# A change to a kernel

A Trainium2 kernel in Tile. Each change is traced through the code before it is run; then its result is given, and at the end why.

## The inputs

From the reference program:

~~~python
D_MODEL = 1024
BATCH = 1
SEQ = 1024
DEPTH = 2
N_MIXERS = 2
RWKV_HEAD = 64
RWKV_HEADS = D_MODEL // RWKV_HEAD
DECAY_LORA = 64
AAA_LORA = 64
MV_LORA = 32
GATE_LORA = 160
GN_EPS = 64e-5
N_RWKV_BRANCHES = 6
ATT_HEADS = 16
QK_HEAD = 64
V_HEAD = 64
Q_LORA = 256
KV_LORA = 128
IDX_HEADS = 8
IDX_DIM = 64
TOPK_MAX = 256
Q_BLOCK = 128
DSA_IN = Q_LORA + KV_LORA + IDX_DIM + IDX_HEADS
REL_BUCKETS = 32
REL_MAX_DIST = 128
D_FF = 2816
CONV_W = 3
DN_ALPHA = (2 * DEPTH) ** 0.25
DN_BETA = (8 * DEPTH) ** -0.25
LN_EPS = 1e-5
kernel_name = "hybrid_rwkv7_dsa_convffn_deepnorm"
~~~

The reference program's inputs, by name, type and shape:

~~~text
x: float32 [1, 1024, 1024]
ln_g: float32 [2, 2, 1024]
ln_b: float32 [2, 2, 1024]
rwkv_mix: float32 [1, 6, 1024]
rwkv_w_rkv: float32 [1, 3, 1024, 1024]
rwkv_w0: float32 [1, 1024]
rwkv_w1: float32 [1, 1024, 64]
rwkv_w2: float32 [1, 64, 1024]
rwkv_a0: float32 [1, 1024]
rwkv_a1: float32 [1, 1024, 64]
rwkv_a2: float32 [1, 64, 1024]
rwkv_v0: float32 [0, 1024]
rwkv_v1: float32 [0, 1024, 32]
rwkv_v2: float32 [0, 32, 1024]
rwkv_g1: float32 [1, 1024, 160]
rwkv_g2: float32 [1, 160, 1024]
rwkv_k_k: float32 [1, 1024]
rwkv_k_a: float32 [1, 1024]
rwkv_r_k: float32 [1, 16, 64]
rwkv_lnx_g: float32 [1, 1024]
rwkv_lnx_b: float32 [1, 1024]
rwkv_w_o: float32 [1, 1024, 1024]
dsa_w_in: float32 [1, 1024, 456]
dsa_q_norm_g: float32 [1, 256]
dsa_kv_norm_g: float32 [1, 128]
dsa_w_uq: float32 [1, 256, 1024]
dsa_w_uk: float32 [1, 16, 64, 128]
dsa_w_uv: float32 [1, 16, 128, 64]
dsa_w_qidx: float32 [1, 256, 512]
dsa_kidx_g: float32 [1, 64]
dsa_kidx_b: float32 [1, 64]
dsa_w_o: float32 [1, 1024, 1024]
rel_bias: float32 [32, 16]
ffn_w_up: float32 [2, 1024, 5632]
ffn_conv_w: float32 [2, 3, 5632]
ffn_conv_b: float32 [2, 5632]
ffn_w_down: float32 [2, 2816, 1024]
~~~

## The kernel

This version passes the check below. Parts that the changes do not touch are left out, as marked.

~~~python
import math
from contextlib import ExitStack, nullcontext
import concourse.bass as bass
import concourse.tile as tile
from concourse import mybir
F32 = mybir.dt.float32
F32R = mybir.dt.float32r
BF16 = mybir.dt.bfloat16
AF = mybir.ActivationFunctionType
ALU = mybir.AluOpType
AX = mybir.AxisListType
D = 1024
T = 1024
KT = 8
E05 = math.exp(-0.5)
ALPHA = 4.0 ** 0.25
LN_EPS = 1e-5
GN_EPS = 64e-5
F_FF = 2816
NF = F_FF // 128
V_MIX, V_W0, V_A0, V_KK, V_KA, V_RK = 0, 48, 56, 64, 72, 80
V_CW, V_CB = 88, 88 + 2 * 3 * 44
V_END = V_CB + 2 * 44
B_LG, B_LB, B_LN = 0, 1, 2
class Ctx:
    pass
class Rows:
    def __init__(self, pool, name):
        self.tiles = [pool.tile([128, D], F32, name=f"{name}_{i}") for i in range(8)]
    def __getitem__(self, idx):
        r, c = idx if isinstance(idx, tuple) else (idx, slice(None))
        return self.tiles[r.start // 128][:, c]
def f32(ap):
    return ap.bitcast(F32)
def split(k, raw, hi, lo, hi_eng="a", lo_eng="p"):
    nc = k.nc
    if hi_eng == "a":
        nc.scalar.copy(hi, raw)
    elif hi_eng == "v":
        nc.vector.tensor_copy(hi, raw)
    else:
        nc.gpsimd.tensor_scalar(hi, raw, 1.0, 0.0, ALU.mult, ALU.add)
    eng = nc.vector if lo_eng == "v" else nc.gpsimd
    eng.tensor_tensor(lo, raw, f32(hi), ALU.subtract)
def mm3(k, ps, lhs, rhs, start, stop, **kw):
    mm = k.nc.tensor.matmul
    mm(ps, lhs[0], rhs[0], start=start, stop=False, **kw)
    mm(ps, lhs[0], rhs[1], start=False, stop=False, **kw)
    mm(ps, lhs[1], rhs[0], start=False, stop=stop, **kw)
def rstd_of(k, pool, var, n, eps, scale=1.0, tag="rs"):
    nc = k.nc
    ve = pool.tile([128, n], F32, name="ve", tag=tag + "v", bufs=2)
    nc.vector.tensor_scalar(ve, var, scale, eps, ALU.mult, ALU.add)
    rs = pool.tile([128, n], F32, name="rs", tag=tag + "r", bufs=2)
    nc.gpsimd.tensor_tensor(rs, ve, k.mhalf[:, :n], ALU.pow)
    return rs
def layer_norm_rows(k, pool, res, g, b, out, eng="pp", sums=None, junk=None):
    nc = k.nc
    def tiny(name, n=1):
        return pool.tile([128, n], F32, name=name, tag=name, bufs=2)
# ... lines 61 to 84 left out
def load_rows(k, pool, idx, tag, bufs):
    t = pool.tile([128, D], F32, name=f"row{idx}", tag=tag, bufs=bufs)
    k.nc.sync.dma_start(t, k.bvec[idx : idx + 1, :].to_broadcast([128, D]))
    return t
def wsplit(k, u, ap, n=512, lo_eng="v", raw=None):
    raw = (raw or u)("wr")[:, :n]
    lo, hi = u("wl", F32R)[:, :n], u("wh", F32R)[:, :n]
    k.nc.sync.dma_start(raw, ap)
    split(k, raw, hi, lo, "a", lo_eng)
    return hi, lo
def out_z(k, acc, Z, z, g):
    zt = [z(tt, g) for tt in range(4)]
    for i in range(4):
        pt = acc("zt")
        for tt in range(4):
            k.nc.tensor.transpose(pt[:, tt * 128 : (tt + 1) * 128], zt[tt][:, i * 128 : (i + 1) * 128], k.ident)
        split(k, pt, Z[:, 0, i], Z[:, 1, i], "a", "v")
    return Z
def residual(k, r, src, row, ch, ps):
    k.nc.sync.dma_start(r, src[row : row + 128, ch * 512 : (ch + 1) * 512])
    k.nc.vector.scalar_tensor_tensor(r, r, ALPHA, ps, ALU.mult, ALU.add)
def norm_store(k, pool, r, lnw, dst, row, eng="pp", **kw):
    layer_norm_rows(k, pool, r, *lnw, r, eng, **kw)
    for ch in range(2):
        k.nc.sync.dma_start(dst[row : row + 128, ch * 512 : (ch + 1) * 512], r[ch])
# ... lines 110 to 113 left out
        for kt in range(KT):
# ... lines 115 to 119 left out
        for tt in range(4):
# ... lines 121 to 125 left out
    for tt in range(4):
# ... lines 127 to 130 left out
    def w_of(kt, ch, u, lo_eng):
        return wsplit(k, u, w_ap[kt * 128 : (kt + 1) * 128, ch * 512 : (ch + 1) * 512], lo_eng=lo_eng, raw=raw)
    def part(tt, ch, kt, w):
        Zk = Z[kt // 4][:, :, kt % 4, tt * 128 : tt * 128 + 128]
        mm3(k, a[tt, ch], (Zk[:, 0], Zk[:, 1]), w, kt == 0, kt == KT - 1)
    late, order = {}, [(kt, 1) for kt in range(4)] + [(kt, ch) for ch in range(2) for kt in range(4, KT)]
    order = order[12 - nlate :]
    for tt in range(4):
        a[tt, 0] = acc("wo")
    for kt in range(4):
        w = w_of(kt, 0, u, CFG[("d" if raw is None else "") + "wl"][kt])
        for tt in range(4):
# ... lines 143 to 147 left out
        for tt in pair:
            a[tt, 1] = acc1("wo")
        for kt in range(4):
# ... lines 151 to 155 left out
    for tt in range(4):
# ... lines 157 to 163 left out
def run(gen, n=1 << 30):
    for _ in range(n):
        if next(gen, gen) is gen:
            return
def interleave(main, n, *sides):
    done = [0] * len(sides)
    for i, _ in enumerate(main):
        for j, (side, m) in enumerate(sides):
            want = min(m, -(-m * (i + 1) // n))
            run(side, want - done[j])
            done[j] = want
    for side, m in sides:
        run(side)
def chain(*gens):
    for g in gens:
        yield from g
def once(f, *args):
    f(*args)
    yield
PHASE = 1024
SKEW = 576
class Even:
    def __init__(self, tc, name, first=False, **kw):
        self.parts, self.first, self.odd = [], first, {}
        for n in ("odd", ""):
            cm = tc.tile_pool(name=name + n, bufs=1, reuse_waits="tile", **kw)
            self.parts.append((cm, cm.__enter__()))
    def tile(self, shape, dtype, name, tag=None, bufs=1):
        n = mybir.dt.size(dtype)
        for x in shape[1:]:
            n *= x
        kw = dict(name=name, tag=tag, bufs=bufs) if tag else dict(name=name)
        if n % PHASE == 0 and tag not in self.odd:
            return self.parts[1][1].tile(shape, dtype, **kw)
        key = tag or name
        self.odd[key] = max(self.odd.get(key, 0), -(-n // 32) * 32 * bufs)
        return self.parts[0][1].tile(shape, dtype, **kw)
    def close(self):
        rest = (SKEW * self.first - sum(self.odd.values())) % PHASE
        if rest:
            self.parts[0][1].tile([128, rest // 4], F32, name="rest")
        for cm, _ in reversed(self.parts):
            cm.__exit__(None, None, None)
class Pools:
    def __init__(self, tc):
        self.tc, self.open = tc, {}
    def add(self, name, **kw):
        return Even(self.tc, name, **kw)
    def psum(self, name, **kw):
        cm = self.tc.tile_pool(name=name, bufs=1, reuse_waits="tile", space=bass.MemoryType.PSUM, **kw)
        pool = cm.__enter__()
        self.open[id(pool)] = cm
        return pool
    def close(self, *pools):
        for p in pools:
            if isinstance(p, Even):
                p.close()
            else:
                self.open.pop(id(p)).__exit__(None, None, None)
CFG = {'order': 'k0 r0 a0 A0 v0 l0 x0 d0 b0 i0 x1 l1 w0 W0 r1 d1', 'da': 'p', 'db': 'p', 'kk': 'p', 'uv': 'a', 'go': 'v', 'gz': 'p', 'wr': 'pppv', 'wk': 'vp', 'wv': 'pv', 'xl': 'ppp', 'xp': 'vppppppp', 'p1': 'q0 w q5 i4 t1 at i5', 'n1': 27, 'n2a': 26, 'n2b': 19, 'n3': 20, 'n4': 12, 'qp': 2, 'lag': 2, 'cm': 'pppp', 'phc': 'aaaa', 'olc': 'a', 'qm': 'av', 'quq': 'p', 'quk': 'v', 'sh': 16, 'tc': 'a', 'kve': 'a', 'cB': 'a', 'cU': 'a', 'cY': 'a', 'cV': 'aaaa', 'cR': 'aaaa', 'cT': 'a', 'cM': 'a', 'cUV': 'v', 'sq': 'a', 'kkE': 'a', 'pfl': 'n', 'l2': 'v', 'l1': 'v', 'wo0': 'vppvppvp', 'wl': 'ppvv', 'wl2': 'v', 'wl3': 'vv', 'gz2': 'v', 'yq': 'a', 'pfo': 0, 'pf0': 0, 'pf1': 1, 'pf2': 2, 'dwo0': 'pppppppp', 'dwl': 'vvvv', 'dwl2': 'v', 'dwl3': 'vv', 'tke': 'av', 'rt': 'f2 l0 z f0 f1 p0 p2 l1 f3 p1 p3 p4 l2 l4 l5 l3', 'dt': 'l0 a z l1 p0 p4 p2 p3 p1 l5 l2 l3 l4', 'eT1': 'pvpvvvpv', 'eT3': 'pvpvpppv', 'fs0': 'x0 x1 y1 y0 x2 y2 x3 y3 r0 r1 u0 r3 u3 r2 u4 u6 u2 u7 u5 u1', 'fs1': 'x0 y0 x1 x3 y1 x2 y2 r0 u0 y3 r1 r2 u1 r3 u3 u4 u2 u5 u6 u7', 'eT2': 'vvvvvvvv', 'e22': 'vvvvvvvv', 'eR': 'vvvvvvvv', 'tkp': 'vv', 'kvs': 1, 'ln0': 'pp', 'ln1': 'vv', 'ln2': 'pppppppv', 'ln3': 'pppppppv', 'ln4': ['pp', 'pp'], 'gl': 2, 'ga': '0g1g', 'dl0': 'pppppvppp'}
CP = lambda k, n: k.nc.vector.tensor_copy if n == "v" else k.nc.scalar.copy
def rwkv(k, src, dst):
    nc, tc = k.nc, k.tc
    E = lambda n: nc.vector if CFG[n] == "v" else nc.gpsimd
    pools = Pools(tc)
    P_, M_ = pools.add("rw", first=True, side="left"), pools.add("rwm", side="left")
    PS = pools.psum("rwps")
    DR = k.dram
    zs = Rows(DR, "zs")
    gsc = DR.tile([2, 160, 512], F32, name="gsc")
    def u(name, dt=F32):
        return P_.tile([128, 512], dt, name=name, tag="u", bufs=k.NU)
    def t(name, dt=F32):
        return M_.tile([128, 512], dt, name=name, tag="t", bufs=5)
    def w4(name, shape):
        return P_.tile(shape, F32, name=name, tag="w", bufs=1)
    def acc(name):
        return PS.tile([128, 512], F32, name=name, tag="acc", bufs=4)
    def mi(name):
        return PS.tile([128, 512], F32, name=name, tag="mi", bufs=1)
    def ud(name):
        return PS.tile([128, 512], F32, name=name, tag="ud", bufs=1)
    def stp(name):
        return PS.tile([128, 512], F32, name=name, tag="st", bufs=2)
    maskA = M_.tile([128, 128], F32, name="maskA")
    nc.sync.dma_start(maskA, k.c_maskA)
    selB = M_.tile([40, 4, 128], F32R, name="selB")
# ... lines 251 to 253 left out
    bsel = M_.tile([128, 2], F32, name="bsel")
    nc.sync.dma_start(bsel, k.c_bsel)
    smask = M_.tile([128, 512], F32, name="smask")
    nc.vector.memset(smask, 1.0)
    nc.vector.memset(smask.rearrange("p (c i) -> p c i", i=64)[:, :, 0:1], 0.0)
    omka = M_.tile([128, 8], F32, name="omka")
    nc.vector.tensor_scalar(omka, k.vec[:, V_KA : V_KA + 8], -1.0, 1.0, ALU.mult, ALU.add)
    omm = M_.tile([128, 48], F32, name="omm")
    nc.vector.tensor_scalar(omm, k.vec[:, V_MIX : V_MIX + 48], -1.0, 1.0, ALU.mult, ALU.add)
    SB = [M_.tile([128, 4, 2, 64], F32, name=f"S{g}") for g in range(2)]
    for z in SB:
        nc.gpsimd.memset(z, 0.0)
    wa2 = M_.tile([128, 1024], F32, name="wa2")
    nc.sync.dma_start(wa2[:64], k.w_w2[:64])
    nc.sync.dma_start(wa2[64:], k.w_a2[64:])
    halo = M_.tile([128, 8], F32, name="halo")
# ... lines 270 to 272 left out
    def load_x(hf):
        xT = P_.tile([128, 8, 513], F32, name="xT", tag="xT", bufs=1)
        nc.vector.tensor_copy(xT[:, :, 0:1], halo[:, :, None])
        for tt in range(4):
            for g in range(2):
# ... lines 278 to 281 left out
                for i in range(4):
                    nc.tensor.transpose(pt[:, i * 128 : (i + 1) * 128], xr[:, i * 128 : (i + 1) * 128], k.ident)
                o = xT[:, 4 * g : 4 * g + 4, 1 + 128 * tt : 129 + 128 * tt]
                iv = pt.rearrange("p (a b) -> p a b", a=4)
# ... lines 286 to 292 left out
    def mixed(hf, kt, n, eng):
        xT = st[hf]["xT"]
        xm, lo, hi = t("xm"), u("xml", F32R), u("xmh", F32R)
        c = V_MIX + 8 * n + kt
        nc.scalar.activation(xm, xT[:, kt, 1:513], AF.Copy, scale=omm[:, c - V_MIX : c - V_MIX + 1])
        nc.vector.scalar_tensor_tensor(xm, xT[:, kt, 0:512], k.vec[:, c : c + 1], xm, ALU.mult, ALU.add)
        split(k, xm, hi, lo, "a", eng)
        return hi, lo
    def wtile(ap, n=512, lo_eng="v"):
        return wsplit(k, u, ap, n, lo_eng, raw)
    def raw(name):
        return P_.tile([128, 512], F32, name=name, tag="raw", bufs=3)
    def lora1(hf):
        xT = st[hf]["xT"]
        a = [acc("la") for _ in range(4)]
        for kt in range(KT):
            xx = t("xx")
            nc.vector.tensor_tensor(xx, xT[:, kt, 0:512], xT[:, kt, 1:513], ALU.subtract)
            w = raw("wl1")[:, :288]
            nc.sync.dma_start(w, k.w_l1[kt * 128 : (kt + 1) * 128, :])
# ... lines 313 to 319 left out
            for b, n, c0, c1, p0 in ((0, 3, 0, 64, 0), (1, 4, 64, 128, 64), (2, 5, 128, 256, 0), (3, 5, 256, 288, 96)):
                nc.tensor.matmul(
                    a[b][p0 : p0 + c1 - c0], w[:, c0:c1], xm[n], start=kt == 0, stop=kt == KT - 1
                )
        h = M_.tile([128, 512], F32, name="h", tag="h", bufs=1)
# ... lines 325 to 334 left out
    PF = [CFG['pf0'], CFG['pf1'], CFG['pf2']]
    kept = {}
    def pair(key, make, again):
        if key in kept:
            hi, lo = u(key[0] + "h", F32R), u(key[0] + "l", F32R)
            for i, x in enumerate((hi, lo)):
                nc.sync.dma_start(f32(x), kept[key][i])
            return hi, lo
        hi, lo = make()
        if again:
            kept[key] = DR.tile([2, 128, 512], F32, name="kept_" + "_".join(map(str, key)))
            for i, x in enumerate((hi, lo)):
                (nc.scalar, nc.sync)[i].dma_start(kept[key][i], f32(x))
        return hi, lo
    def operands(hf, n, g, kt):
        def w():
            return wtile(
                k.w_rkv[n, kt * 128 : (kt + 1) * 128, g * 512 : (g + 1) * 512],
                lo_eng=(p_ := CFG[("wr", "wk", "wv")[n]])[kt % len(p_)],
            )
        return (
            pair(("w", n, g, kt), w, hf == 0),
            pair(("xm", hf, n, kt), lambda: mixed(hf, kt, n, CFG["xp"][kt]), g == 0),
        )
    def prefetch(hf, n, g, m):
        for kt in range(m):
            ahead[hf, n, g, kt] = operands(hf, n, g, kt)
    def proj(hf, n, g, token_major):
        a = [acc("pa") for _ in range(4)]
        for kt in range(KT):
            w, xm = ahead.pop((hf, n, g, kt), None) or operands(hf, n, g, kt)
            f, e = kt == 0, kt == KT - 1
            for m in range(4):
                sl = slice(m * 128, (m + 1) * 128)
                if token_major:
                    mm3(k, a[m], (xm[0][:, sl], xm[1][:, sl]), w, f, e)
                else:
                    mm3(k, a[m], (w[0][:, sl], w[1][:, sl]), xm, f, e)
        return a
    def vproj(hf, g):
        a = proj(hf, 2, g, True)
        if g == 0 and CFG["pfl"] == "n":
            prefetch(hf, 0, 1, PF[0])
        v = un[hf, g]["v"] = []
        for tt in range(4):
            v.append(M_.tile([128, 512], F32, name="v", tag="v", bufs=4))
            CP(k, CFG["cV"][tt])(v[tt], a[tt])
    def slot(ap, x):
        return ap.rearrange("p (c x i) -> p c x i", x=2, i=64)[:, :, x, :]
    def v2(ap):
        return ap.rearrange("p (c i) -> p c i", i=64)
    def lora2(hf, g):
        h_ = st[hf]
        AR = P_.tile([128, 4, 1024], F32, name="AR", tag="AR", bufs=2)
        BK = P_.tile([128, 4, 1024], F32, name="BK", tag="BK", bufs=1)
        s = un[hf, g] = dict(AR=AR, BK=BK)
        for i in range(4):
            p = 4 * g + i
            for o, q, v0 in ((v2(BK[:, i, :512]), slice(0, 64), V_W0), (slot(AR[:, i], 0), slice(64, 128), V_A0)):
                ps = acc("l2")
                nc.tensor.matmul(ps, wa2[q, 128 * p : 128 * p + 128], h_["h"][q], start=True, stop=True)
                s["last"] = nc.scalar.activation(o, v2(ps), AF.Sigmoid, bias=k.vec[:, v0 + p : v0 + p + 1])
    inverted = []
    def decays(hf, g):
        s = un[hf, g]
        AR, BK = s["AR"], s["BK"]
        PC = M_.tile([128, 4, 8], F32, name="PC", tag="PC", bufs=2)
        s.update(PC=PC)
# ... lines 403 to 419 left out
    def head_sums(ps, src_, i):
        for tt in range(4):
            nc.tensor.matmul(
                ps[:, tt, 2 * i : 2 * i + 2], src_[:, tt * 128 : (tt + 1) * 128], bsel, start=True, stop=True
            )
    def kproj(hf, g):
        s = un[hf, g]
        AR, BK = s["AR"], s["BK"]
# ... lines 428 to 448 left out
        rn = M_.tile([128, 4, 8], F32, name="rn", tag="rn", bufs=1)
# ... lines 450 to 452 left out
        for tt in range(4):
            nc.tensor.transpose(rt[:, tt * 128 : (tt + 1) * 128], rn[:, tt], k.ident)
        rnb = M_.tile([40, 512], F32R, name="rnb", tag="rnb", bufs=1)
# ... lines 456 to 462 left out
    def bonus(hf, g):
        s = un[hf, g]
        AR, BK = s["AR"], s["BK"]
        bon = M_.tile([128, 4, 8], F32, name="bon", tag="bon", bufs=2)
# ... lines 467 to 478 left out
    def rproj(hf, g):
        AR = un[hf, g]["AR"]
        a = proj(hf, 0, g, False)
        prefetch(hf, 1, g, PF[1])
        for i in range(4):
            CP(k, CFG["cR"][i])(slot(AR[:, i], 1), v2(a[i]))
    def prep(hf, g, half):
        s = un[hf, g]
        AR, BK = s["AR"], s["BK"]
        if half == 0:
            s["MA"], s["B"] = [], []
        for c in range(4 * half, 4 * half + 4):
            cs = slice(128 * c, 128 * c + 128)
            if c % 4 == 0:
                MA = M_.tile([128, 4, 8, 128], F32, name="MA", tag="MA", bufs=2)
# ... lines 494 to 504 left out
            B = M_.tile([128, 4, 128], F32, name="B", tag="B", bufs=8)
            ps = ud("bps").rearrange("p (a i) -> p a i", a=4)
            for i in range(4):
                nc.tensor.transpose(ps[:, i], BK[:, i, cs], k.ident)
            CP(k, CFG["cB"])(B, ps)
            s["B"].append(B)
    def invert(hf, g):
        s = un[hf, g]
        Ln = [m.rearrange("p c a i -> p (c a) i") for m in s["MA"]]
        Lt = P_.tile([128, 32, 32], F32, name="Lt", tag="Lt", bufs=1)
        for sub in range(2):
            for b in range(2):
                q = slice(64 * sub + 32 * b, 64 * sub + 32 * b + 32)
                nc.vector.transpose(
                    Lt[q], Ln[sub][64 + 32 * b : 96 + 32 * b, :, 32 * b : 32 * b + 32].rearrange("p n i -> p i n")
                )
        tmp = M_.tile([128, 256], F32, name="ltmp")
        for j in range(1, 31):
            n = 31 - j
            tv = tmp[:, : n * j].rearrange("p (n j) -> p n j", j=j)
            nc.vector.tensor_tensor(
                tv,
                Lt[:, j + 1 :, j : j + 1].to_broadcast([128, n, j]),
                Lt[:, j : j + 1, :j].to_broadcast([128, n, j]),
                ALU.mult,
            )
            nc.vector.tensor_tensor(Lt[:, j + 1 :, :j], Lt[:, j + 1 :, :j], tv, ALU.add)
        nc.vector.memset(Lt.rearrange("p a b -> p (a b)")[:, 0:1024:33], 1.0)
        for sub in range(2):
            L = Ln[sub]
            TX = w4("TX", [128, 32, 32])
# ... lines 536 to 538 left out
            for b in range(2):
                q = slice(64 + 32 * b, 96 + 32 * b)
                tr = nc.vector.transpose(
                    L[q, :, 32 * b : 32 * b + 32].rearrange("p n i -> p i n"),
# ... lines 543 to 546 left out
            for o in (0, 16):
                ps = (mi if o else ud)("xps").rearrange("p (n i) -> p n i", i=32)
                for n in range(16):
                    nc.tensor.matmul(ps[96:, n], L[64:96, o + n, 32:64], TX[64:96, o + n], start=True, stop=True)
                CP(k, CFG["cT"])(TX[96:, o : o + 16], ps[96:])
            for o in (0, 16):
                ps = (mi if o else ud)("tps").rearrange("p (n i) -> p n i", i=32)
                for n in range(16):
                    nc.tensor.matmul(ps[64:96, n], TX[96:, o + n], L[96:, o + n, 32:64], start=True, stop=True)
                CP(k, CFG["cM"])(L[64:96, o : o + 16, 32:64], ps[64:96])
    def uv_fill(hf, g, c):
        s = un[hf, g]
        if c == 0:
            s["UV"] = []
            s["lgb"] = [M_.tile([128, 512], F32, name=n, tag=n, bufs=1) for n in ("lg", "lb")]
            for j, z in ((B_LG, 0), (B_LB, 1)):
                nc.sync.dma_start(
                    s["lgb"][z], k.bvec[j : j + 1, 512 * g : 512 * g + 512].to_broadcast([128, 512])
                )
        q, tt = c % 2, c // 2
        UV = M_.tile([128, 8, 64], F32, name="UV", tag="UV", bufs=2)
        v = s["v"][tt]
        v3 = v.rearrange("p (a v) -> p a v", v=64)
        (nc.scalar.copy(UV[:64], v3[64 * q : 64 * q + 64]) if CFG["uv"] == "a" else E("uv").tensor_scalar(UV[:64], v3[64 * q : 64 * q + 64], 1.0, 0.0, ALU.mult, ALU.add))
        nc.gpsimd.memset(UV[64:], 0.0)
        if q == 1:
            nc.gpsimd.tensor_tensor(v3, v3, s["bon"][:, tt, :, None].to_broadcast([128, 8, 64]), ALU.mult)
            nc.gpsimd.tensor_tensor(v, v, s["lgb"][1], ALU.add)
        return UV
    def wkv(hf, g, c):
        s = un[hf, g]
        MA, B, AR = s["MA"][c // 4][:, c % 4], s["B"][c], s["AR"]
        q, tt = c % 2, c // 2
        if q == 0:
            s["y"] = M_.tile([128, 512], F32, name="y", tag="y", bufs=2)
        S = SB[g]
        UV = s["UV"].pop(0) if c else uv_fill(hf, g, 0)
        sp = stp("sps").rearrange("p (a v) -> p a v", v=64)
        for i in range(8):
            m = 128 if i == 0 else 64
            nc.tensor.matmul(sp[:m, i], MA[:, i, :m], UV[:, i], start=i == 0, stop=False, skip_group_check=True)
        for i in range(4):
            nc.tensor.matmul(
                sp[:, 2 * i : 2 * i + 2], AR[:, i, 128 * c : 128 * c + 128], S[:, i], start=False, stop=i == 3,
                skip_group_check=True,
            )
        if c < 7:
            s["UV"].append(uv_fill(hf, g, c + 1))
        U0 = M_.tile([128, 8, 64], F32, name="U0", tag="U0", bufs=1)
        CP(k, CFG["cU"])(U0[64:], sp[:64])
        ups = PS.tile([128, 8, 64], F32, name="ups", tag="ud", bufs=1)
        for i in range(8):
            nc.tensor.matmul(ups[64:, i], MA[64:, i, :64], U0[64:, i], start=True, stop=True)
        CP(k, CFG["cUV"])(UV[64:], ups[64:])
        dps = PS.tile([128, 4, 64], F32, name="dps", tag="ud", bufs=1)
        for i in range(4):
            for h in range(2):
                hs = slice(64 * h, 64 * h + 64)
                nc.tensor.matmul(dps[hs, i], B[:, i, hs], UV[:, 2 * i + h], start=True, stop=True)
        for h in range(2):
            hs = slice(64 * h, 64 * h + 64)
            nc.vector.tensor_tensor(S[hs, :, h], S[hs, :, h], dps[hs], ALU.add)
            last = nc.vector.tensor_tensor(
                S[hs, :, h], S[hs, :, h], s["PC"][hs, :, c : c + 1].to_broadcast([64, 4, 64]), ALU.mult
            )
        for i in range(8):
            r0 = 64 if i == 0 else 0
            nc.tensor.matmul(
                sp[64:, i], MA[r0:, i, 64:], UV[r0:, i], start=False, stop=True, skip_group_check=True
            )
        CP(k, CFG["cY"])(s["y"][64 * q : 64 * q + 64], sp[64:].rearrange("p a v -> p (a v)"))
        if c >= 2 and q == 0:
            gnorm_out(hf, g, tt - 1, last)
        if q == 1:
            gnorm(hf, g, tt)
        if c == 7:
            gnorm_out(hf, g, 3, None)
    def gnorm(hf, g, tt):
# ... lines 625 to 627 left out
        mu = M_.tile([128, 8], F32, name="mu", tag="gnm", bufs=3)
        nc.vector.tensor_reduce(mu, y3, AX.X, ALU.add)
        nc.vector.tensor_scalar(mu, mu, -1.0 / 64, None, ALU.mult)
        nc.vector.tensor_tensor(y3, y3, mu[:, :, None].to_broadcast([128, 8, 64]), ALU.add)
        sq = M_.tile([128, 512], F32, name="ysq", tag="tg", bufs=1)
        if CFG["yq"] == "a":
# ... lines 634 to 636 left out
        vs = M_.tile([128, 8], F32, name="vs", tag="gvs", bufs=3)
        nc.vector.tensor_reduce(vs, sq.rearrange("p (a v) -> p a v", v=64), AX.X, ALU.add)
        s["gn"] = y, rstd_of(k, M_, vs, 8, GN_EPS, 1.0 / 64, tag="gn")
    def gnorm_out(hf, g, tt, after):
        s = un[hf, g]
        y, rs = s["gn"]
        y3 = y.rearrange("p (a v) -> p a v", v=64)
        z = s["v"][tt]
        with tc.issue_after(after.ins) if after is not None else nullcontext():
            nc.vector.tensor_tensor(y3, y3, rs[:, :, None].to_broadcast([128, 8, 64]), ALU.mult)
            E("go").tensor_tensor(y, y, s["lgb"][0], ALU.mult)
            E("gz").tensor_tensor(z, z, y, ALU.add)
        row = (hf * 4 + tt) * 128
        nc.sync.dma_start(zs[row : row + 128, 512 * g : 512 * g + 512], z)
    def post(hf):
        gl, gh = u("gl", F32R), u("gh", F32R)
        gr = raw("gr")
        nc.sync.dma_start(gr, gsc[hf, 0:128])
        split(k, gr, gh, gl, "a", "v")
        gr, gs = raw("gr"), u("gs", F32R)
        for j in range(4):
            nc.sync.dma_start(gr[32 * j : 32 * j + 32], gsc[hf, 128:160])
        nc.scalar.copy(gs, gr)
        nc.vector.tensor_tensor(gs[32:64], gr[32:64], f32(gs[32:64]), ALU.subtract)
        nc.vector.tensor_tensor(gs[96:], gr[96:], f32(gs[96:]), ALU.subtract)
        g2 = {}
        def z(tt, g, acc=acc):
            if g not in g2:
# ... lines 665 to 667 left out
                nc.scalar.copy(g2s, g2r)
                nc.vector.tensor_tensor(g2s[64:], g2r[64:], f32(g2s[64:]), ALU.subtract)
                g2[g] = g2h, g2l, g2s
            g2h, g2l, g2s = g2[g]
            zt = u("zt")
            row = (hf * 4 + tt) * 128
            tsl = slice(tt * 128, tt * 128 + 128)
            nc.sync.dma_start(zt, zs[row : row + 128, g * 512 : (g + 1) * 512])
            gp = acc("gp")
            mm3(k, gp, (gh[:, tsl], gl[:, tsl]), (g2h, g2l), True, False)
            nc.tensor.matmul(gp, gs[:, tsl], g2s, start=False, stop=True)
            nc.vector.tensor_tensor(zt, zt, gp, ALU.mult)
            return zt
        def prep_z(g, tag, bufs, acc=acc):
            Z = P_.tile([128, 2, 4, 512], F32R, name="Z", tag=tag, bufs=bufs)
            return out_z(k, acc, Z, lambda tt, g: z(tt, g, acc), g)
        lnw = lambda: [load_rows(k, P_, B_LN + i, t_, 1) for i, t_ in enumerate(("w", "Lt"))]
        def res():
            if hf and k.rows:
                r = k.rows()
                return [r[:, :512], r[:, 512:]]
            return [u("res"), u("res")]
        def finish(Z):
# ... lines 691 to 694 left out
            def wlate(name, dt=F32):
                if not spare:
                    room = P_.tile([128, 8, 512], F32R, name="wl", tag="AR", bufs=2)
                    spare.extend(room[:, i] for i in range(8))
                return spare.pop(0)
# ... lines 700 to 736 left out
    first, last = finish0(Z0), finish1(Z1)
# ... lines 738 to 748 left out
STRASSEN = {"11": "11", "12": "21", "S2": "T2", "S1": "T1", "S3": "T3", "S4": "22", "22": "T4"}
def ffn(k, layer, src, dst):
# ... lines 751 to 753 left out
    P_ = pools.add(f"ffp{layer}", first=layer == 1, side=near)
    L_ = N_ = None
    bufs = {"P": (3, 12), "L": (4, 0), "N": (0, 6)} if layer == 0 else {"P": (2, 12), "L": (5, 0), "N": (0, 7)}
    hd = [k.dram.tile([2, 128, T], F32, name=f"hd{layer}_{i}") for i in range(NF // 2)]
    def t4(name, dt=F32, pool=None, shape=(128, 1024)):
        pool = pool or P_
        return pool.tile(list(shape), dt, name=name, tag="t", bufs=bufs["P" if pool is P_ else "N"][1])
    def big(name, pool, shape=(128, 2, 4, 512), dt=F32R):
        return pool.tile(list(shape), dt, name=name, tag="big", bufs=bufs["P" if pool is P_ else "L"][0])
    def sm(name):
        return N_.tile([128, 2, 512], F32, name=name, tag="sm", bufs=3)
    def sub(o, a, b, eng=None):
        (eng or nc.vector).tensor_tensor(o, a, b, ALU.subtract)
    X, raws = {}, {}
    def eng(n):
        return nc.vector if n == "v" else nc.gpsimd
# ... lines 770 to 786 left out
        def put(n, v, lo_eng):
            split(k, v, X[n][:, 0, :, sl], X[n][:, 1, :, sl], "a", lo_eng)
# ... lines 789 to 807 left out
    def x_rest(tt):
        sl = slice(128 * tt, 128 * tt + 128)
        for i, n in enumerate(("T3", "T4")):
            split(k, raws[tt][:, i], X[n][:, 0, :, sl], X[n][:, 1, :, sl], "a", CFG["eT3"][4 * layer + tt])
    W = {}
    def w_load(f, pool=None):
        W[f] = {}
        for j, c in enumerate((f, NF + f)):
            wr = t4("wr", pool=pool)
            nc.sync.dma_start(
                wr.rearrange("p (a b) -> p a b", a=8),
                k.w_up[layer].rearrange("(a p) c -> p a c", p=128)[:, :, c * 128 : (c + 1) * 128],
            )
            for i in range(2):
                W[f][f"{j + 1}{i + 1}"] = wr[:, 512 * i : 512 * i + 512]
# ... lines 823 to 838 left out
    def w_mm(ps, f, n, x, start, stop):
        o = W[f].pop("o" + n)
        for kt in range(4):
            cs = slice(128 * kt, 128 * kt + 128)
            mm3(
                k, ps, (o[:, 0, cs], o[:, 1, cs]), (X[x][:, 0, kt], X[x][:, 1, kt]), start and kt == 0,
                stop and kt == 3, skip_group_check=True,
            )
    P = {}
    def bank(name, pool=None):
        return (pool or PX).tile([128, 512], F32, name=name, tag="b", bufs=4)
# ... lines 850 to 857 left out
        ps = p[bk]
        w_mm(ps, f, n, STRASSEN[n], n in ("11", "S1", "12"), n in ("12", "S4", "22"))
# ... lines 860 to 883 left out
    def gated(f):
        u = P.pop(f)["u"]
        gate, val = conv(u[0], f), conv(u[1], NF + f)
        nc.scalar.activation(gate, gate, AF.Silu)
        nc.vector.tensor_tensor(val, val, gate, ALU.mult)
        nc.sync.dma_start(hd[f // 2][f % 2], val)
# ... lines 890 to 893 left out
        def row():
            r = xrs[4 + len(xrs)] = t4("xr")
            return r
# ... lines 897 to 900 left out
    for tt in range(4):
# ... lines 902 to 905 left out
    L_, N_ = pools.add(f"ffl{layer}", first=layer == 0, side=far), pools.add(f"ffn{layer}", side=far)
    PX, PY = pools.psum(f"ffpx{layer}", side="left"), pools.psum(f"ffpy{layer}", side="right")
    if not psum:
        for tt in range(4):
# ... lines 910 to 917 left out
    two = [PX, PY]
    def x_part(o):
        if o == "r":
            return x_rest(rest.pop(0))
        if o == "y":
            return run(half.pop(0))
        half.append(x_T(more.pop(0), lambda: bank("pt", two[0])))
        run(half[-1], 1)
        two.reverse()
    half, more, rest = [], [4, 5, 6, 7], [0, 1, 2, 3]
    first = [(f, n) for f in range(2) for n in ("11", "12")]
    first += [(f, n) for n in list(STRASSEN)[2:] for f in range(2)]
    last = [(f, n) for n in STRASSEN for f in (NF - 2, NF - 1)]
    steps = first + [(f, n) for f in range(2, NF - 2) for n in STRASSEN] + last
    AHEAD = 4
# ... lines 933 to 955 left out
    NPAIR, LAST = NF // 2, 2
    ops, hold, lnw, sums, rows = {}, {}, [], {}, {}
# ... lines 958 to 977 left out
    def d_mm(ps, hf, p, tt, ch):
        hh, hl, w = ops[hf, p]
        for f in range(2):
            ts = slice(512 * f + 128 * tt, 512 * f + 128 * tt + 128)
            cs = slice(512 * ch, 512 * ch + 512)
            mm3(
                k, ps, (hh[:, ts], hl[:, ts]), (w[:, 2 * f, cs], w[:, 2 * f + 1, cs]), p == f == 0,
                p == NPAIR - 1 and f == 1,
            )
    def d_end(ps, hf, tt, ch):
        for p in range(NPAIR - LAST, NPAIR):
            d_mm(ps, hf, p, tt, ch)
        if ch == 1:
            sums[hf, tt] = L_.tile([128, 2], F32, name="lns", tag="lns", bufs=4)
        r = rows[hf][:, tt, 512 * ch : 512 * ch + 512]
        nc.vector.scalar_tensor_tensor(
            r, r, ALPHA, ps, ALU.mult, ALU.add, accum_out=sums[hf, tt][:, ch : ch + 1]
        )
    def d_norm(hf, tt):
        r = [rows[hf][:, tt, 512 * ch : 512 * ch + 512] for ch in range(2)]
        kw = {} if layer else dict(
            sums=sums[hf, tt], junk=L_.tile([128, 512], BF16, name="lnj", tag="lnj", bufs=1)
        )
        norm_store(
            k, L_, r, lnw, dst, 128 * (4 * hf + tt), CFG["ln4"][layer] if (hf, tt) != (1, 3) else "pv", **kw
        )
# ... lines 1004 to 1009 left out
    for i, (hf, p) in enumerate(steps):
# ... lines 1011 to 1017 left out
        if p == 4:
            rows[hf] = big("acc", L_, (128, 4, 1024), F32)
            for tt in range(4):
                nc.sync.dma_start(rows[hf][:, tt], src[(4 * hf + tt) * 128 : (4 * hf + tt + 1) * 128, :])
            for z in range(0 if lnw else 2):
                if layer == 0:
                    lnw.append(L_.tile([128, D], F32, name=f"lnw{z}"))
                else:
                    lnw.append(sm("lnw").rearrange("p a b -> p (a b)"))
                i_ = B_LN + 4 * layer + 2 + z
                nc.sync.dma_start(lnw[z], k.bvec[i_ : i_ + 1, :].to_broadcast([128, D]))
        if (hf, p) == (0, NPAIR - 1):
            for ch, tt in order:
# ... lines 1031 to 1033 left out
    for tt in range(4):
# ... lines 1035 to 1038 left out
        for tt in range(4):
            yield
    for tt in range(4):
# ... lines 1042 to 1046 left out
def dsa(k, src, dst):
    nc, tc = k.nc, k.tc
    TOPK = 256
    NEG = -1e30
    pools = Pools(tc)
    P_, T_, PL = pools.add("dsp", side="right"), pools.add("dst", side="right"), pools.psum("dspl", side="right")
    zs = Rows(k.dram, "zd")
    def u(name, dt=F32):
        return P_.tile([128, 512], dt, name=name, tag="u", bufs=6)
    def tagged(pool, tag, bufs, cols=512):
        return lambda name, dt=F32: pool().tile([128, cols], dt, name=name, tag=tag, bufs=bufs)
    p_, m_ = lambda: P_, lambda: M_
    qr, ph_, qw = tagged(p_, "qr", 2), tagged(p_, "ph", 3), tagged(m_, "qw", 4)
    cm_, ol_ = tagged(m_, "cm", 3, 256), tagged(m_, "ols", 1)
    def w4(name, shape=(128, 1024), dt=F32):
        return P_.tile(list(shape), dt, name=name, tag="tmp", bufs=8)
    def ps_tile(tag, name):
        bufs = {"l": 4, "tp": 2, "o": 1, "ol": 1}[tag]
        return (PL if tag == "l" else PS).tile([128, 512], F32, name=name, tag=tag, bufs=bufs)
    def acc(name):
        return ps_tile("l", name)
    def big(name, shape):
        return P_.tile(list(shape), F32R, name=name, tag="big", bufs=3)
    def small(name, n, dt=F32, bufs=4, pool=None):
        return (pool or M_).tile([128, n], dt, name=name, tag=name, bufs=bufs)
    rows = {}
    def x_load(tt):
        rows[tt] = []
        for g in range(2):
            xr = u("xr")
            nc.sync.dma_start(xr, src[tt * 128 : tt * 128 + 128, 512 * g : 512 * g + 512])
            rows[tt].append(xr)
    wqk = k.dram.tile([8, 2, 128, 512], F32, name="wqk")
    uq = T_.tile([128, 8, 256], F32, name="uq", tag="toep", bufs=1)
    nc.sync.dma_start(uq, k.w_uq.rearrange("p (h c) -> p h c", h=8))
    for h4 in range(2):
        uk = u("uk")
        nc.sync.dma_start(uk, k.w_uk[:, 512 * h4 : 512 * h4 + 512])
        for g in range(2):
            gs = slice(64 * g, 64 * g + 64)
            for kt in range(2):
                ps = acc("wqk")
                for h in range(4):
                    hc = slice(128 * h, 128 * h + 128)
                    nc.tensor.matmul(
                        ps[:, hc], uq[gs, 4 * h4 + h, 128 * kt : 128 * kt + 128], uk[gs, hc], start=True, stop=True
                    )
                o, lo = u("wqk"), u("wqkl", F32R)
                nc.scalar.activation(o, ps, AF.Copy, scale=0.125)
                hi = ph_("wqkh", F32R)
                split(k, o, hi, lo, "a", CFG["quq"])
                for j, w in enumerate((hi, lo)):
                    nc.sync.dma_start(wqk[4 * g + 2 * h4 + kt, j], f32(w))
    win = []
    for kt in range(KT):
        wt = w4("win", (128, 2, 512), F32R)
        raw = qr("wr")
        nc.sync.dma_start(raw[:, :456], k.w_in[kt * 128 : (kt + 1) * 128, :])
        split(k, raw[:, :456], wt[:, 0, :456], wt[:, 1, :456], "a", "pv"[kt % 2])
        win.append(wt)
    grow = ph_("grow")
    nc.sync.dma_start(grow, k.dsa_rows[0:1, :].to_broadcast([128, 512]))
    kv = P_.tile([128, 8, 128], F32, name="kv")
    widx = P_.tile([128, 8, 8], F32, name="widx")
    yield
    xt, hts = {}, {}
    def x_T(tt):
        if tt % 2 == 0:
            xt[tt // 2] = big("X", (128, 2, 8, 256))
        X = xt[tt // 2]
        for g in range(2):
            pt = acc("pt")
            for i in range(4):
                nc.tensor.transpose(
                    pt[:, i * 128 : (i + 1) * 128], rows[tt][g][:, i * 128 : (i + 1) * 128], k.ident
                )
            pv = pt.rearrange("p (a b) -> p a b", a=4)
            sl = (slice(4 * g, 4 * g + 4), slice(128 * (tt % 2), 128 * (tt % 2) + 128))
            nc.scalar.copy(X[:, 0, sl[0], sl[1]], pv)
            nc.vector.tensor_tensor(X[:, 1, sl[0], sl[1]], pv, f32(X[:, 0, sl[0], sl[1]]), ALU.subtract)
    def w_in(t8):
        X = xt[t8 // 2]
        ps = acc("win")
        tsl = slice(128 * (t8 % 2), 128 * (t8 % 2) + 128)
        for kt in range(KT):
            mm3(
# ... lines 1133 to 1135 left out
        va = small("va", 3, pool=P_)
        junk = qr("junk")
        nc.scalar.activation(junk[:, :256], ps[:, :256], AF.Square, scale=1.0 / 16, accum_out=va[:, 0:1])
        nc.scalar.activation(
            junk[:, 256:384], ps[:, 256:384], AF.Square, scale=128.0 ** -0.5, accum_out=va[:, 1:2]
        )
        st = small("st", 6, pool=P_)
# ... lines 1143 to 1149 left out
        if t8 == 0:
            hts[8] = T_.tile([128, 4, 512], F32, name="hn", tag="wq", bufs=1)
# ... lines 1152 to 1155 left out
        )
        nc.vector.tensor_scalar(hn[:, 384:448], ps[:, 384:448], mv[:, 0:1], rs[:, 2:3], ALU.subtract, ALU.mult)
        nc.vector.tensor_scalar(widx[:, t8, :], ps[:, 448:456], 8.0 ** -0.5 * 0.125, None, ALU.mult)
        nc.vector.tensor_tensor(hn[:, 384:448], hn[:, 384:448], grow[:, 384:448], ALU.mult)
# ... lines 1160 to 1164 left out
    def h_T(t8):
        pt = acc("ht")
        for i in range(4):
            nc.tensor.transpose(pt[:, i * 128 : (i + 1) * 128], hts[t8][:, i * 128 : (i + 1) * 128], k.ident)
        pv = pt.rearrange("p (a b) -> p a b", a=4)
        ksl = slice(128 * t8, 128 * t8 + 128)
        nc.scalar.copy(XTh[:, :, ksl], pv)
        nc.vector.tensor_tensor(XTl[:, :, ksl], pv, f32(XTh[:, :, ksl]), ALU.subtract)
    done = [None]
    LAG = CFG['lag']
    pend = []
    for tt in range(8):
# ... lines 1177 to 1179 left out
    pend += [(w_in, 7)]
    def early(n):
        for _ in range(n):
            f, tt = pend.pop(0)
            r = f(tt)
            if f is w_in:
                done[0] = r
    for tt in range(8):
        x_load(tt)
        if tt >= LAG:
            early(2)
        yield
    M_, PS = pools.add("dsm", first=True, side="left"), pools.psum("dsps", side="left")
    XTh = M_.tile([128, 4, 1024], F32R, name="XTh")
    XTl = M_.tile([128, 4, 1024], F32R, name="XTl")
    early(len(pend) - 2)
    for tt in range(4):
        h_T(tt)
    def w_in_rest():
        early(1)
        yield
        for tt in (4, 5):
            h_T(tt)
        early(1)
        yield
        for tt in (6, 7):
            h_T(tt)
        yield
    wq_ = T_.tile([128, 4, 512], F32R, name="wq", tag="wq", bufs=1)
    wq = []
    for kt in range(2):
        raw = qr("wr")
        nc.sync.dma_start(raw, k.w_qidx[kt * 128 : (kt + 1) * 128, :])
        wq.append((wq_[:, 2 * kt], wq_[:, 2 * kt + 1]))
        split(k, raw, *wq[kt], "a", "p")
    c31 = M_.tile([128, 16], F32, name="c31")
    nc.sync.dma_start(c31, k.c31[0:1, :].to_broadcast([128, 16]))
    toep = []
    def load_toep(g, after):
        t_ = T_.tile([128, 8, 256], F32, name="toep", tag="wq" if g else "toep", bufs=1)
        toep.append(t_)
        nc.sync.dma_start(t_, k.toep[:, 8 * g : 8 * g + 8])
        for h in range(0, 8, 2):
            with tc.issue_after(after.ins):
                nc.gpsimd.tensor_tensor(
                    t_[:, h : h + 2], t_[:, h : h + 2],
                    c31[:, 8 * g + h : 8 * g + h + 2, None].to_broadcast([128, 2, 256]), ALU.subtract,
                )
    load_toep(0, done[0])
    wuv = M_.tile([128, 16, 64], F32, name="wuv")
    nc.sync.dma_start(wuv, k.w_uv)
    cmask = M_.tile([128, 256], F32, name="cmask")
# ... lines 1232 to 1236 left out
    QS = {}
    def qidx(lo, n):
        QS[lo] = big("QS", (128, 8, n))
        for m in range(4):
            cs = slice(128 * m, 128 * m + 128)
            ps = acc("qi")
            for kt in range(2):
# ... lines 1244 to 1247 left out
            for j in range(2):
                q_, pj = QS[lo][:, 2 * m + j], ps[64 * j : 64 * j + 64, :n]
                nc.scalar.copy(q_[:64], pj)
                if j:
                    nc.scalar.copy(q_[64:], pj)
                    nc.vector.tensor_tensor(q_[64:], pj, f32(q_[64:]), ALU.subtract)
                else:
                    nc.vector.tensor_tensor(q_[64:], pj, f32(q_[:64]), ALU.subtract)
    sc = {}
    def indexer(b):
        W = 128 * (b + 1)
        s = M_.tile([128, W], F32, name=f"sc{b}")
        sc[b] = s
        lo = 256 if b < 4 else 512
        qs = slice(128 * b - lo, 128 * b - lo + 128)
        for n0 in range(0, W, 512):
            n1 = min(W, n0 + 512)
            n = n1 - n0
            for h in range(8):
                ps = acc("si")
                q_ = QS[lo][:, h, qs]
                nc.tensor.matmul(ps[:, :n], q_, XTh[:, 3, n0:n1], start=True, stop=False)
                nc.tensor.matmul(ps[:, :n], q_, XTl[:, 3, n0:n1], start=False, stop=True)
                r = u("relu")
                nc.scalar.activation(r[:, :n], ps[:, :n], AF.Relu)
# ... lines 1273 to 1284 left out
    def topk(blocks):
        tag = f"_{blocks[0]}"
        st = []
        def cj():
            return M_.tile([128, 1024], I16, name="cj", tag="cj", bufs=2)
        def tiny(s, name, dt=F32):
            return M_.tile([128, 1], dt, name=f"{name}{s['i']}{tag}")
        def half(s, dt, i):
            return sc[s["b"]].bitcast(dt).rearrange("p (a b) -> p a b", b=2)[:, :, i]
# ... lines 1294 to 1308 left out
        def block(s):
            W, act = s["W"], s["act"]
            h = s["h"] = M_.tile([128, 1024], I16, name="top", tag=f"top{s['i']}", bufs=1)[:, :W]
            lk = M_.tile([128, 1024], U16, name="low", tag=f"low{s['i']}", bufs=1)[:, :W]
# ... lines 1313 to 1356 left out
    def qabs(pr, g):
        Q = big("Q", (128, 2, 8, 256))
        qa[pr, g] = Q
        ts = slice(256 * pr, 256 * pr + 256)
        for h4 in range(2):
# ... lines 1362 to 1385 left out
    def logits(b, g, g4):
        W = 128 * (b + 1)
        near = min(W, 256)
        far = W - near
        Q = qa[b // 2, g]
# ... lines 1391 to 1393 left out
        sums = live[b, g][0]
        pt = live[b, g, g4] = []
        for h4 in range(4):
# ... lines 1397 to 1427 left out
    def kv_split():
        for i in range(2):
            hi = M_.tile([128, 512], F32R, name="kvh", tag=f"top{i}", bufs=1)
            lo = M_.tile([128, 512], F32R, name="kvl", tag=f"low{i}", bufs=1)
            split(k, kv[:, 4 * i : 4 * i + 4].rearrange("p a b -> p (a b)"), hi, lo, "a", "p")
            kvs.append((hi, lo))
    def values(b, g, g4):
# ... lines 1435 to 1437 left out
        sums, ops = live[b, g]
        ol = ps_tile("ol", "ol")
        ph = {}
        for kt in range(b + 2):
            if kt <= b:
# ... lines 1443 to 1447 left out
                if kvs:
                    ph[kt] = ph_("ph", F32R), M_.tile([128, 512], F32R, name="pl", tag="cj", bufs=2)
# ... lines 1450 to 1460 left out
        for h4 in range(4):
# ... lines 1462 to 1478 left out
    def z_of(hf, g, ps):
        def z(tt, g):
            if (4 * hf + tt, g) == (7, 1):
                return live["z"]
            zt = u("zt")
            row = (hf * 4 + tt) * 128
            nc.sync.dma_start(zt, zs[row : row + 128, 512 * g : 512 * g + 512])
            return zt
        return out_z(k, ps, big("Z", (128, 2, 4, 512)), z, g)
    def res():
        r = k.rows() if k.rows else w4("res")
        return [r[:, :512], r[:, 512:]]
    def lnw():
        return [load_rows(k, P_, B_LN + 4 + i, "tmp", 8) for i in range(2)]
    units = [(2 * pr + bb, g, g4) for pr in range(4) for g in range(2) for bb in range(2) for g4 in range(2)]
    def attention(u0, u1, n1):
        for n in range(u0, u1):
            if n == 0:
                logits(*units[0])
            if n % 4 == CFG["qp"] and n // 4 < 7:
                qabs((n // 4 + 1) // 2, (n // 4 + 1) % 2)
                yield
            if n + 1 < n1:
                logits(*units[n + 1])
                yield
            values(*units[n])
            yield
    win_rest = w_in_rest()
    def mix(main, *sides):
        done = [0] * len(sides)
        for i, _ in enumerate(main):
            for j, (side, m, n) in enumerate(sides):
                want = min(m, -(-m * (i + 1) // n))
                run(side, want - done[j])
                done[j] = want
        for side, m, n in sides:
            run(side)
# ... lines 1516 to 1533 left out
    Z = [z_of(0, g, acc) for g in range(2)]
# ... lines 1535 to 1537 left out
    last = iter(["ol", "o", "tp", "tp"])
    spare = []
    def wlate(name, dt=F32):
        if name == "wr":
            return u(name)
        if not spare:
            room = [big("wl", (128, 8, 512))] + [
                T_.tile([128, 4, 512], F32R, name="wl", tag=t_, bufs=1) for t_ in ("toep", "wq")
            ]
            for t_ in room + [w4("wl", (128, 2, 512), F32R) for _ in range(4)]:
                spare.extend(t_[:, i] for i in range(t_.shape[1]))
        return spare.pop(0)
    Z = [z_of(1, 0, acc)]
# ... lines 1551 to 1566 left out
_INS = ["x", "w_rkv", "w_l1", "w_w2", "w_a2", "w_g2", "w_g2s", "w_wo", "w_up", "w_down", "w_in", "w_qidx", "w_uq", "w_uk", "w_uv", "w_wo2", "toep", "c31",
        "dsa_rows", "vecs", "bvec", "c_ident", "c_maskA",
        "c_selB", "c_bsel"]
_BUCKET_STARTS = [0, 1, 2, 3, 4, 5, 6, 7, 8, 9, 10, 11, 12, 13, 14, 15, 16, 19, 21, 24, 27, 31, 35, 40, 46, 52, 59, 67,
                  77, 87, 99, 113]
def host_layout(i):
    import numpy as np
    A = lambda n: np.asarray(i[n])
# ... lines 1575 to 1587 left out
    uq = A("dsa_w_uq")[0].reshape(256, 2, 8, 64).transpose(1, 3, 2, 0)
# ... lines 1589 to 1614 left out
    o["c_maskA"] = np.tile(np.concatenate([lt, le], 1), (2, 1))
# ... lines 1616 to 1624 left out
def setup(tc, args, es):
# ... lines 1626 to 1631 left out
    k.dram = es.enter_context(tc.tile_pool(name="scratch", bufs=1, space=bass.MemoryType.DRAM))
    C = es.enter_context(tc.tile_pool(name="consts", bufs=1, reuse_waits="tile"))
    k.ident = C.tile([128, 128], F32, name="ident")
    k.nc.sync.dma_start(k.ident, k.c_ident)
    k.vec = C.tile([128, V_END], F32, name="vec")
    k.nc.sync.dma_start(k.vec, k.vecs)
    k.mhalf = C.tile([128, 16], F32, name="mhalf")
    k.nc.gpsimd.memset(k.mhalf, -0.5)
    return k
def trunk(tc, *args):
    with ExitStack() as es:
        k = setup(tc, args[:-1], es)
        out = args[-1]
        x1, x2, x3 = (Rows(k.dram, f"x{i}") for i in (1, 2, 3))
        drive([rwkv(k, k.x, x1), ffn(k, 0, x1, x2), dsa(k, x2, x3), ffn(k, 1, x3, out)])
def drive(phases):
    for i, ph in enumerate(phases):
        next(ph)
        if i:
            for _ in phases[i - 1]:
                next(ph)
            if i < len(phases) - 1:
                next(ph)
    run(phases[-1])
def kernel(**inputs):
# ... lines 1657 to 1664 left out
    for name in _INS:
        a = _np.ascontiguousarray(host[name])
        arrays[f"in_{name}_dram"] = a
        args.append(nc.dram_tensor(f"in_{name}_dram", a.shape, _mybir.dt.from_np(a.dtype), kind="ExternalInput").ap())
    args.append(nc.dram_tensor("out_0_dram", (T, D), F32, kind="ExternalOutput").ap())
# ... lines 1670 to 1674 left out
~~~

## The check

Each version is built for the chip and then run in the instruction-level simulator with its race detector on. The run must end, and the outputs must be finite and agree with the reference within bounds. A version can fail by a data race, a semaphore race, a deadlock, NaN or inf, wrong values, a read of memory that it has not written, or a refusal by the build. The simulator fills memory that was never written with NaN and refuses most reads of bytes that still belong to an earlier tile. Tile gives a tile its slot at its first write; tiles of one tag take their slots in the order in which the code first writes them, while other ready work may be reordered; a deadlock over slots is found when the kernel is built. The race detector takes semaphore waits and drains, with what follows from them, as order. Queue order serves between TensorE's matmuls and transposes, except in the row-tile case below; on another engine it does not order a compute instruction's write after an earlier compute instruction's read, whatever the distance. It also counts as data races, when nothing orders them, two engines on one PSUM bank and 32-partition quadrant, reads included; two matmuls from different row tiles of one tiling mode into one bank and quadrant; and two Pool instructions in which different Q7 cores both read or both write the same 16 partitions, the cores being counted from each operand's start partition. A wait on an engine's compute instruction covers its earlier compute instructions. Most reads of SBUF or PSUM bytes last written under another tensor's name are refused, padding included.

## Change 1, to the kernel above

~~~diff
--- before.py
+++ after.py
@@ -260,7 +260,7 @@
     nc.vector.tensor_scalar(omka, k.vec[:, V_KA : V_KA + 8], -1.0, 1.0, ALU.mult, ALU.add)
     omm = M_.tile([128, 48], F32, name="omm")
     nc.vector.tensor_scalar(omm, k.vec[:, V_MIX : V_MIX + 48], -1.0, 1.0, ALU.mult, ALU.add)
-    SB = [M_.tile([128, 4, 2, 64], F32, name=f"S{g}") for g in range(2)]
+    SB = [M_.tile([128, 4, 64], F32, name=f"S{g}") for g in range(2)]
     for z in SB:
         nc.gpsimd.memset(z, 0.0)
     wa2 = M_.tile([128, 1024], F32, name="wa2")
@@ -586,10 +586,12 @@
             m = 128 if i == 0 else 64
             nc.tensor.matmul(sp[:m, i], MA[:, i, :m], UV[:, i], start=i == 0, stop=False, skip_group_check=True)
         for i in range(4):
-            nc.tensor.matmul(
-                sp[:, 2 * i : 2 * i + 2], AR[:, i, 128 * c : 128 * c + 128], S[:, i], start=False, stop=i == 3,
-                skip_group_check=True,
-            )
+            for h in range(2):
+                hs = slice(64 * h, 64 * h + 64)
+                nc.tensor.matmul(
+                    sp[:, 2 * i + h], AR[hs, i, 128 * c : 128 * c + 128], S[hs, i], start=False, stop=i == 3,
+                    skip_group_check=True,
+                )
         if c < 7:
             s["UV"].append(uv_fill(hf, g, c + 1))
         U0 = M_.tile([128, 8, 64], F32, name="U0", tag="U0", bufs=1)
@@ -603,12 +605,8 @@
             for h in range(2):
                 hs = slice(64 * h, 64 * h + 64)
                 nc.tensor.matmul(dps[hs, i], B[:, i, hs], UV[:, 2 * i + h], start=True, stop=True)
-        for h in range(2):
-            hs = slice(64 * h, 64 * h + 64)
-            nc.vector.tensor_tensor(S[hs, :, h], S[hs, :, h], dps[hs], ALU.add)
-            last = nc.vector.tensor_tensor(
-                S[hs, :, h], S[hs, :, h], s["PC"][hs, :, c : c + 1].to_broadcast([64, 4, 64]), ALU.mult
-            )
+        nc.vector.tensor_tensor(S, S, dps, ALU.add)
+        last = nc.vector.tensor_tensor(S, S, s["PC"][:, :, c : c + 1].to_broadcast([128, 4, 64]), ALU.mult)
         for i in range(8):
             r0 = 64 if i == 0 else 0
             nc.tensor.matmul(
~~~

### Trace

1. The diff, hunk by hunk.
- Hunk 1: `SB[g]` shrinks from `[128, 4, 2, 64]` to `[128, 4, 64]` fp32, pool `M_`, names `S0`, `S1`; the `memset` loop is unchanged.
- Hunk 2: each of the four state matmuls into `sp` (PSUM tag `st`, `bufs=2`) becomes two, with operands `AR[hs, i, ...]` and `S[hs, i]` on 64 partitions and output `sp[:, 2 * i + h]`.
- Hunk 3: four VectorE instructions on 64 partitions become two on 128; operands `S`, `dps` (PSUM tag `ud`) and `s["PC"]`; `last` is the new multiply.

2. Allocation. The old tile holds 4·2·64·4 = 2048 bytes per partition, a multiple of `PHASE = 1024`. The new one holds 4·64·4 = 1024 bytes, and `n % PHASE == 0` still sends it to `self.parts[1]`. `self.odd` and the `rest` padding do not change. The pool shrinks by 2 KiB in total, so space cannot be the fault. `nc.gpsimd.memset(z, 0.0)` writes all 128 partitions of each tile under its own name before the first read in `wkv`.

3. Does the arithmetic survive? The old update wrote only `S[hs, :, h]`, so `S[0:64, i, 1]` and `S[64:128, i, 0]` stayed zero. The old matmul computed `sp[:, 2i+h] += AR[:, i, cs].T @ S[:, i, h]` over 128 rows, and for each h only the rows of `hs` contributed. The new matmul contracts over exactly those rows: `AR[hs, i, cs].T @ S[hs, i]`. New `S[p, i]` equals old `S[p, i, h]` for p in half h. The products are the same, less the zero terms.

4. Shapes of the new matmuls. `AR` is `[128, 4, 1024]`; c = 0 takes columns 0:128, c = 3 takes 384:512, c = 7 takes 896:1024. The stationary operand is `[64, 128]`, the moving operand `S[hs, i]` is `[64, 64]`, the output `sp[:, 2i+h]` is `[128, 64]` fp32. Both inputs are in SBUF and start on the same partition, 0 or 64. The Trainium skill, page "TensorE: Matmul & The Clock Gate", states that the row of the tile position comes from the start partition of `lhsT` and `rhs`, at 0, 32, 64 or 96. Both starts are on that list, so the operands are legal, and h = 0 is row tile 0 while h = 1 is row tile 64.

5. Written-bits. The first matmul, `sp[:m, i]` with i = 0 and m = 128, carries `start=True` and clears the bits of the whole bank on four quadrants. It sets them for block 0 on partitions 0–127; i = 1..7 set them on partitions 0–63 only. A new matmul into block 0 adds on all partitions. Into blocks 1–7 it adds on partitions 0–63 and overwrites on 64–127, setting those bits. Each block gets one state matmul, as each got one before. The closing loop with `r0 = 64 if i == 0 else 0` then adds onto set bits. `stop=i == 3` now marks two matmuls, and the last-matmul flag does not alter the bits. Taken one at a time, the sums are right.

6. Where do the new matmuls land? `sp` is a `[128, 512]` fp32 tile, 2048 bytes per partition, one bank. Block 2i+h occupies bytes 256·(2i+h) to 256·(2i+h+1). The TensorE sequence in any chunk c:
- i = 0: rows 0–63 write bytes 0–256; rows 64–127 write bytes 256–512.
- i = 1: rows 0–63 write 512–768; rows 64–127 write 768–1024.
- i = 3: rows 0–63 write 1536–1792; rows 64–127 write 1792–2048.

Every one of them writes partitions 0–127, all four quadrants of that one bank. All eight have a 64-row, 128-column stationary operand, one tiling mode.

7. Does anything order the h = 0 matmul against the h = 1 matmul after it? They are neighbours on the TensorE queue. The Trainium skill, page "PSUM — Partial Sum Buffer", states that different row tiles may not access one bank at the same time, that software must synchronise them, and that two such writes into one bank and quadrant were measured to raise the collision error at four or more fp32 columns; these have 64. Different columns of the bank do not help. The check names the same pair as a data race and exempts it from queue order. Tile serialises same-bank accesses of two different engines, but gives two TensorE instructions queue order only, and both outputs here lie in the single tile `sp`.

8. Could an operand wait separate them? Only a wait on an instruction that itself follows the h = 0 matmul, or on that matmul's completion, would serve. The h = 1 matmul reads `AR[64:128, i]` and `S[64:128, i]`. `S` was last written by the `memset` at c = 0 and by the whole-tile multiply of chunk c − 1 afterwards. The printed writer of `AR`, `CP(k, CFG["cR"][i])(slot(AR[:, i], 1), v2(a[i]))`, belongs to `rproj` and does not depend on `sp`. The writers in `decays` and `kproj` are partly left out; they precede `wkv` in the dataflow. None of these follows the h = 0 matmul. The two outputs share no byte, and Tile gives two TensorE instructions queue order only, so no wait comes from the shared bank. `skip_group_check=True` adds no wait. The pair is unordered, first at i = 0 of the first `wkv` call, and at all seven changes of row tile in every chunk.

9. How does the passing code treat nearby cases? In `lora2` the two row halves `q` each take their own `ps = acc("l2")`. The `dps[hs, i]` matmuls contract over 128 rows and differ in column tile and quadrant. The `ups` matmuls all use rows 64–127. In the closing loop, i = 0 uses 64 rows and the rest 128, two tiling modes. The old zero-padded `S` kept the state matmuls at 128 rows, and hunk 2 removes that protection.

10. Hunk 3. `dps` is `[128, 4, 64]`, fully written by the eight matmuls over both halves, and matches the new `S`. The add has one PSUM input. The multiply has two SBUF inputs, both starting at partition 0; `PC[:, :, c : c + 1]` is `[128, 4, 1]` and broadcasts to `[128, 4, 64]`, the union of the two old halves. The write of `S` after the TensorE reads, and the multiply after the add, are tile dependencies that Tile guards with semaphores. `last` still supplies `after.ins` to `gnorm_out`. The removed instructions took with them only waits on the same tiles, which the new ones inherit.

11. Weighing. Space, shapes, initialisation, written-bits and the VectorE update all close. The remaining fault is in steps 6 to 8: consecutive matmuls from row tiles 0 and 64, one tiling mode, into the same bank and quadrants of `sp`, with no wait between them on any schedule. A refusal at build time is conceivable, but no printed line shows one. The forecast is a data race on the `st` bank in the first `wkv` call.

Verdict before the run: it fails with a data race (chance of passing: 6 in 100).

### Result

The version failed with a data race.

~~~text
PsumBankConflict: PSUM bank conflict (core 0): PE WRITE(sps_1680) and the earlier PE WRITE(sps_1680) both use PSUM bank 5, partitions 0-31, and nothing orders them: the earlier instruction is PE instruction #658 and engine PE is only synchronized with PE instructions through #614. PSUM collision: two Tensor Engine matmuls from different row tiles (stationary operands at SBUF partitions 0 and 64, tiling mode 64x128) write the same PSUM bank quadrant (partitions 0-127 and 0-127) without ordering. The PE array runs different row tiles of one tiling mode concurrently; on trn2 this is NRT error 1004 (PSUM_COLLISION) at 4 or more fp32 columns per matmul and silently wrong sums at 1-2 columns.
Prior Instruction I-1689 :  PE Matmult out=[dt.float32@sps_1680_set:[[512, 128], [1, 64]]] in=[dt.float32@S0_129_set:[[256, 64], [1, 64]], dt.float32@AR_330_set:[[4096, 64], [1, 128]]] start_tensor_calc=False stop_tensor_calc=False tile_size=(64, 128) tile_position=(0, 0) 
Current Instruction I-1690 :  PE Matmult out=[dt.float32@sps_1680_set+64:[[512, 128], [1, 64]]] in=[dt.float32@S0_129_set+16384:[[256, 64], [1, 64]], dt.float32@AR_330_set+262144:[[4096, 64], [1, 128]]] start_tensor_calc=False stop_tensor_calc=False tile_size=(64, 128) tile_position=(64, 0) 
~~~

## Trying a fix

Steps 6 to 8 found it: instructions I-1689 and I-1690 are the h = 0 and h = 1 state matmuls at i = 0, row tiles 0 and 64, both into `sps_1680`. The repair needs a cross-engine wait at the row-tile change, which splitting the `U0` copy by head supplies.

~~~diff
--- before.py
+++ after.py
@@ -586,15 +586,18 @@
             m = 128 if i == 0 else 64
             nc.tensor.matmul(sp[:m, i], MA[:, i, :m], UV[:, i], start=i == 0, stop=False, skip_group_check=True)
-        for i in range(4):
-            for h in range(2):
-                hs = slice(64 * h, 64 * h + 64)
+        U0 = M_.tile([128, 8, 64], F32, name="U0", tag="U0", bufs=1)
+        for h in range(2):
+            hs = slice(64 * h, 64 * h + 64)
+            for i in range(4):
                 nc.tensor.matmul(
                     sp[:, 2 * i + h], AR[hs, i, 128 * c : 128 * c + 128], S[hs, i], start=False, stop=i == 3,
                     skip_group_check=True,
                 )
+            CP(k, CFG["cU"])(
+                U0[64:].rearrange("p (i h) v -> p i h v", h=2)[:, :, h],
+                sp[:64].rearrange("p (i h) v -> p i h v", h=2)[:, :, h],
+            )
         if c < 7:
             s["UV"].append(uv_fill(hf, g, c + 1))
-        U0 = M_.tile([128, 8, 64], F32, name="U0", tag="U0", bufs=1)
-        CP(k, CFG["cU"])(U0[64:], sp[:64])
         ups = PS.tile([128, 8, 64], F32, name="ups", tag="ud", bufs=1)
         for i in range(8):
~~~

The even-head copy waits for all four h = 0 matmuls, and Tile makes the h = 1 matmuls wait for that copy, since another engine read the same bank of `sp`. Both copies together still fill `U0[64:]` before `ups`. Bytes and tiles do not change. The `y` copy and slot release should order later reuse of the bank. The remaining risk is that the bank dependency counts only overlapping bytes, or that a later fault was hidden. Chance of passing: 83 in 100.

The patched version passed the check.

The pass confirms that the added wait orders the row tiles and that the compact state's values agree with the reference; the patched version was not run on a chip. The patch cures the fault and keeps the change. It gives up any overlap of the two row tiles, makes two `U0` copies of one, and moves `uv_fill` behind them in program order; that move was not tested alone. The try's word "needs" is too strict: giving each row tile its own PSUM bank would also keep the two apart. No other printed place needs mending.

## Why change 1 failed

The deciding rule is that different row tiles of one tiling mode may not write one PSUM bank and quadrant at the same time, and that software must order them. It stands in the Trainium skill, page "PSUM — Partial Sum Buffer". Before the change, the zero blocks of `S` let each state matmul contract over all 128 rows, so there was one row tile and queue order served. A chip would be harmed too: the same page reports error 1004 at four or more fp32 columns, and these matmuls write 64.

The trace in hindsight. Steps 6 to 8 decided it, and the first run settled that the build did not refuse. Step 8 is too broad in naming the `memset` as the last writer of `S` at c = 0: `SB[g]` serves both values of `hf` and no printed line resets it, so at `hf` = 1 the last writer is the multiply of chunk 7 of `hf` = 0. That write does not follow the h = 0 matmul either, so the conclusion stands. Step 8 also speaks of one printed writer of `AR`, but the printed `lora2` writes `slot(AR[:, i], 0)` too, with `nc.scalar.activation`; that write comes before the matmuls that read it, so it orders nothing between the pair. Step 8 rested partly on left-out lines: "they precede `wkv` in the dataflow", said of the writers in `decays` and `kproj`, was assumed; the message shows that no wait ordered the pair. Step 9 assumed that differing tiling modes protect the closing loop, and the pass agrees. Steps 3, 5 and 10, on the values, the written-bits and the merged VectorE update, were not tested by the first run, which stopped at the conflict; the patched version keeps those parts of the change and its outputs agree with the reference. Step 7's point that Tile serialises two different engines on one bank is what the patch rests on. The check found no second fault in the patched version.

To carry over. When matmuls of one tiling mode run in different row tiles, as when a 128-row matmul is split into 64-row ones, check whether their outputs share a PSUM bank and quadrant. Disjoint columns of one PSUM tile and TensorE queue order do not separate different row tiles; a wait through another engine that follows the first row tile's matmuls does, and so do separate banks.
